# A change to a kernel

A Trainium2 kernel in raw Bass. Each change is traced through the code before it is run; then its result is given, and at the end why.

## The inputs

From the reference program:

~~~python
D_MODEL = 1024
BATCH = 1
SEQ = 256
DEPTH = 2
CTX_LEN = 256
GRID_W = 64
N_BRANCH = 4
BRANCH_W = D_MODEL // 2
RET_HEADS = 4
RET_DH = BRANCH_W // RET_HEADS
RET_CHUNK = 128
SC_KERNEL = 3
CF_KERNEL = 31
ATT_HEADS = 8
ATT_KV_HEADS = 2
ATT_DH = BRANCH_W // ATT_HEADS
ATT_KV_W = ATT_KV_HEADS * ATT_DH
ATT_BLOCK = 128
WINDOW = 128
ROPE_BASE = 10000.0
ROPE_AXIS_FREQS = ATT_DH // 4
EPS = 1e-6
NEG_INF = -1e30
IN_NAMES = ('ret_q', 'ret_k', 'ret_v', 'ret_z',
            'sc_b', 'sc_c', 'sc_x', 'sc_z',
            'cf_glu', 'cf_z',
            'att_q', 'att_k', 'att_v', 'att_z',
            'merge_gates')
IN_SIZES = (BRANCH_W, BRANCH_W, BRANCH_W, BRANCH_W,
            BRANCH_W, BRANCH_W, BRANCH_W, BRANCH_W,
            2 * BRANCH_W, BRANCH_W,
            BRANCH_W, ATT_KV_W, ATT_KV_W, BRANCH_W,
            N_BRANCH * D_MODEL)
IN_TOTAL = sum(IN_SIZES)
N_MIXERS = 2
N_A = (DEPTH + 1) // 2
N_B = DEPTH // 2
D_RNN = D_MODEL
RG_BLOCKS = 4
def setup_inputs(seed=0):
    out = dict(first_inputs(seed))
    for name, value in second_inputs(seed + 1).items():
        if name != "x":
            out[name + "_2"] = value
    return out
def setup_inputs(seed=0):
    import zlib
    import numpy as np
    out = dict(_drawn_inputs(seed))
    spreads = {}
    factors = {'cf_conv_b': 6.894,
     'cf_ln_b': 8.0,
     'att_sink': 8.0,
     'ffn_conv_b_2': 7.082,
     'rg_conv_b_2': 4.303,
     'rg_ba_2': 48.635,
     'rg_bx_2': 22.341,
     'gla_b_alpha_2': 8.0}
    for name, (base, spread) in spreads.items():
        noise = np.random.default_rng([zlib.crc32(name.encode()), seed]).standard_normal(out[name].shape)
        drawn = base * np.exp(spread * noise) if base else spread * noise
        out[name] = jnp.asarray(drawn.astype(out[name].dtype))
    for name, factor in factors.items():
        out[name] = (out[name] * factor).astype(out[name].dtype)
    return out
~~~

## The kernel

This version passes the check below. Parts that the changes do not touch are left out, as marked.

~~~python
from contextlib import ExitStack
import numpy as np
import concourse.bass as bass
from concourse import mybir
F32 = mybir.dt.float32
F32R = mybir.dt.float32r
ACT = mybir.ActivationFunctionType
ALU = mybir.AluOpType
AX_X = mybir.AxisListType.X
P = 128
D = 1024
KT = D // P
S = 256
# ... lines 14 to 32 left out
PARTS = 4
PLAIN = 2
# ... lines 35 to 60 left out
HALF = P // 2
# ... lines 62 to 73 left out
    def does(self, *names):
        self.n += 1
        for name in names:
            assert name not in self.now, name
            self.now[name] = self.n
        return self.sem, 1
    def did(self, name):
        if name in self.now:
            return self.sem, self.now[name]
        return self.sem, (self.known[name] if self.known is not None else 1)
def program(nc, io, counts):
    ctx = ExitStack()
    with ctx:
# ... lines 87 to 92 left out
        vector = Steps(sem("vector_done"), counts["vector"])
        scalar = Steps(sem("scalar_done"), counts["scalar"])
        def emptied(name):
# ... lines 96 to 99 left out
        def used(slab):
# ... lines 101 to 126 left out
        w_hi, w_lo = ([w[:, i] for i in range(PARTS)] for w in w_parts)
# ... lines 128 to 176 left out
        merged = carve(8448, KT, 2 * S)
# ... lines 178 to 181 left out
        def merged_part(l, lo, k):
            if l:
                at = (0, 6400)[k // 4] + OFF + 2 * S * (k % 4) + S * lo
                return arena_r[:, at:at + S]
            if k < 6:
                at = (0, 2304, 6400)[k // 2] + 4 * S * (k % 2) + 2 * S * lo
                return arena_r[:, at:at + 2 * S]
            return (both_lo if lo else both_hi)[:, k, :]
# ... lines 190 to 287 left out
        last_rows = {"rg": PLAIN, "ffn 0": 1, "gla": 1, "ffn 1": 1}
# ... lines 289 to 294 left out
        def row_dev(t):
            return small[:, 10 + t:11 + t]
        def row_inv(t):
            return small[:, 12 + t:13 + t]
# ... lines 299 to 312 left out
        stream, w_units, unit_of = [], [], {}
# ... lines 314 to 331 left out
        def unit_parts(u):
            n, half, _, _, rows = w_units[u]
# ... lines 334 to 463 left out
        def _(pe):
# ... lines 465 to 469 left out
            def open_bank(name):
                n = state_["bank"]
                state_["bank"] += 1
                bank_at[name] = n
                if n >= BANKS:
                    pe.wait_ge(*emptied(order[n - BANKS]))
                order.append(name)
                return psum[n % BANKS]
            order = []
            def keep_clock(n):
                b = state_["bank"]
                if b >= BANKS:
                    pe.wait_ge(*emptied(order[b - BANKS]))
                for _ in range(n):
                    pe.matmul(psum[b % BANKS][:, 0:S], ones, tables[:, 0:S], start=True, stop=True)
            def tile(name, w, c0, rhs, n, free=None):
# ... lines 486 to 489 left out
                m.then_inc(*tensor.does("filled " + name, *([f"used {free}"] if free else [])))
            def unit(name):
# ... lines 492 to 501 left out
            def both_parts(name):
                def ready(k):
                    pe.wait_ge(*scalar.did(f"hi {name}.{k}"))
                    pe.wait_ge(*vector.did(f"lo {name}.{k}"))
                return ready
            def project(name, n, hi=tokens(in_hi), lo=tokens(in_lo), ready=None, tiles=KT, narrow=False):
                if ready:
                    w = unit(name)
                    out = open_bank(name)
                    for k in range(tiles):
                        ready(k)
                        m = three_products(out[:, 0:n], w, k, hi(k, n), lo(k, n), k == 0, k == tiles - 1)
                else:
                    u = unit_of[name]
                    pe.wait_ge(*scalar.did(f"hi {u}"))
                    w = w_hi[u % PARTS], w_lo[u % PARTS], f"used unit {u}"
                    out = open_bank(name)
                    if narrow:
                        pe.matmul(out[0:16, 0:n], w[0][:, 0, 0:16], hi(0, n), start=True, stop=True)
                    for k in range(tiles):
                        pe.matmul(out[:, 0:n], w[0][:, k, :], hi(k, n), start=k == 0, stop=False)
                    for k in range(tiles):
                        pe.matmul(out[:, 0:n], w[0][:, k, :], lo(k, n), start=False, stop=False)
                    pe.wait_ge(*vector.did(f"lo {u}"))
                    for k in range(tiles):
                        m = pe.matmul(out[:, 0:n], w[1][:, k, :], hi(k, n), start=False, stop=k == tiles - 1)
                m.then_inc(*tensor.does("filled " + name, w[2]))
# ... lines 529 to 543 left out
            def turn_tokens(name, src, tiles):
                pe.wait_ge(*scalar.did("rows " + name))
# ... lines 546 to 549 left out
            def mod_rows(p):
# ... lines 551 to 557 left out
                m.then_inc(*tensor.does(f"filled mod row {p}"))
            def mod_cols(p):
                pe.wait_ge(*scalar.did(f"mod row {p}"))
# ... lines 561 to 585 left out
            def start_group(first, second, third, ready):
                opened = {}
                def products(name, k):
                    if name not in opened:
                        opened[name] = unit(name), open_bank(name)
# ... lines 591 to 615 left out
            def sum_all(name, n, tiles):
                out = open_bank(name)
# ... lines 618 to 621 left out
            def added_sums(name, n):
                out = open_bank(name)
# ... lines 624 to 632 left out
            for l in range(2):
# ... lines 634 to 636 left out
                if l == 0:
                    pe.wait_ge(early_landed, 16)
                    def c_row(i):
                        out = open_bank(f"c row {i}")
# ... lines 641 to 643 left out
                        m.then_inc(*tensor.does(f"filled c row {i}"))
# ... lines 645 to 656 left out
                if l == 0:
                    start_group(*todo[:GROUP], both_parts("n1 0"))
                    pe.wait_ge(tables_landed, 16)
                    for name in todo[GROUP:]:
                        project(name, nx)
                else:
# ... lines 663 to 668 left out
                    project_group(todo[:GROUP], LATE_N, both_parts("x1"), *late, before=last_sum)
                    for name in todo[GROUP:LATE_IN]:
                        project(name, LATE_N, *late)
                    for name in todo[LATE_IN:]:
                        project(name, S, ready=both_parts("n1 1") if name == todo[LATE_IN] else None)
                for n in range(BT):
                    project(f"ret_q {l}.{n}", nx)
                for n in range(BT):
                    project(f"ret_k {l}.{n}", 2 * S, ready=both_parts("n1 1 ctx") if l and n == 0 else None)
                for n in range(BT):
                    project(f"ret_v {l}.{n}", 2 * S)
                    if n:
                        turn_tokens(f"ret_v {l}.{n - 1}", act_t[(n - 1) % 2], 2 * ST)
                for n in range(BT):
                    project(f"att_q {l}.{n}", nx)
                    if n == 0:
                        turn_tokens(f"ret_v {l}.{BT - 1}", act_t[(BT - 1) % 2], 2 * ST)
                project(f"att_k {l}", 2 * S)
                project(f"att_v {l}", 2 * S)
                first, in_ret, in_step = side_tiles(l)
                for name in first:
                    project(name, nx)
                    if name == first[0]:
                        turn_tokens(f"att_v {l}", act_t[0], 2 * ST)
                for t in range(ST):
                    out = open_bank(f"kT {l}.{t}")
# ... lines 695 to 698 left out
                for t in range(BT + 1):
                    src = att_q[:, t, 0:S] if t < BT else att_k[:, 0:S]
                    pe.wait_ge(*scalar.did(f"att_q {l}.{t}" if t < BT else f"att_k {l}"))
                    out = open_bank(f"turn {l}.{t}")
# ... lines 703 to 705 left out
                def ret_scores(hd, g):
                    name = f"rs {l}.{hd}.{g}"
                    pe.wait_ge(*scalar.did(f"ret_q {l}.{hd}"))
                    out = open_bank(name)
# ... lines 710 to 713 left out
                def ret_out(hd, g):
# ... lines 715 to 717 left out
                    out = open_bank(name)
# ... lines 719 to 721 left out
                    for t in range(ST):
                        rows = out[:, P * t:P * t + P]
                        for j in range(ST):
                            m = pe.matmul(rows, p_t[:, S * j + P * t:S * j + P * t + P],
                                          ret_v[:, ST * g + j, P * hd:P * hd + P], start=j == 0, stop=g == 1 and j == ST - 1)
                        for d in range(2 if g == 0 else 0):
                            m = pe.matmul(rows, dve_t[hd % 2][:, S * d + P * t:S * d + P * t + P], state[:, hd, d, :],
# ... lines 729 to 732 left out
                for hd in range(HEADS):
                    out = open_bank(f"state {l}.{hd}")
# ... lines 735 to 740 left out
                for n, (hd, g) in enumerate(units):
                    if n:
                        ret_scores(hd, g)
                    if n in in_ret:
                        project(in_ret[n], nx)
# ... lines 746 to 749 left out
                def att_scores(i):
                    g, t, q = att[i]
                    keys = 0 if g == 0 else S
                    for s in range(2):
                        name = f"as {l}.{i}.{s}"
                        rows = slice(64 * s, 64 * s + 64)
                        k_src = att_k if s == t // 2 else att_ks
                        out = open_bank(name)
                        pe.matmul(out[:, 0:2 * S - keys], att_q[rows, t, S * g + P * q:S * g + P * q + P],
                                  k_src[rows, keys:2 * S], start=True, stop=True)\
                            .then_inc(*tensor.does("filled " + name))
                def att_turn(i):
                    g, t, q = att[i]
                    for s in range(2):
                        name = f"at {l}.{i}.{s}"
                        pe.wait_ge(*vector.did(f"att_p {l}.{i}.{s}"))
                        out = open_bank(name)
# ... lines 767 to 769 left out
                def att_out(i):
                    g, t, q = att[i]
                    name = f"ao {l}.{i}"
                    out = open_bank(name)
# ... lines 774 to 781 left out
                def conv_sums():
                    out = open_bank(f"lm {l}")
# ... lines 784 to 791 left out
                for i in range(len(att) + 2):
                    side = in_step[i] if i < len(in_step) else []
                    for name in side[:1]:
                        project(name, nx)
# ... lines 796 to 801 left out
                    for name in side[1:]:
                        project(name, nx)
                    if 1 <= i <= len(att):
                        att_turn(i - 1)
                def heads_turned():
                    for hd in range(HEADS):
                        pe.wait_ge(*vector.did(f"gr {l}.{hd}"))
                        out = open_bank(f"gt {l}.{hd}")
                        for t in range(nx // P):
                            m = pe.transpose(out[:, P * t:P * t + P], ret_o[:, hd, P * t:P * t + P], ident)
                        m.then_inc(*tensor.does(f"filled gt {l}.{hd}"))
                for n in range(BT):
                    project(f"cf_z {l}.{n}", nx)
# ... lines 815 to 820 stand in the diff
                        project(f"gate {l}.{b}.{n}", nx)
                        if n == EARLY_GATES:
                            heads_turned()
                    for i in range(4):
                        for j in range(0 if ahead else 2):
                            project(f"gate {l}.{b}.{2 * i + j}", nx, narrow=bool(l) and i + j == 0)
# ... lines 827 to 835 stand in the diff
                out = open_bank(f"x turned {i}")
                t, h = i // 2, i % 2
                for j in range(4):
                    m = pe.transpose(out[:, P * j:P * j + P], xT[:, 4 * h + j, P * t:P * t + P], ident)
                m.then_inc(*tensor.does(f"filled x turned {i}"))
            def gain_rows(tag):
                pe.wait_ge(*scalar.did(f"row diag {tag}"))
                for i in range(2):
                    out = open_bank(f"gain row {tag}.{i}")
# ... lines 845 to 847 left out
                    m.then_inc(*tensor.does(f"filled gain row {tag}.{i}"))
            def norm_turned(tag, name):
                outs = []
                for t in range(ST):
                    for k in range(KT):
                        if k % 4 == 0:
                            pe.wait_ge(*vector.did(f"x {tag}.{t}.{k // 4}"))
                        if t == 0 and k % 2 == 0:
                            outs.append(open_bank(f"{name} turned {k // 2}"))
# ... lines 857 to 860 left out
                out = open_bank(f"{name} factors")
                for t in range(ST):
                    pe.wait_ge(*vector.did(f"x inv {tag}.{t}"))
# ... lines 864 to 866 left out
            def plain_chunks(tag):
                slabs, outs = [], []
                def products(c, k, t):
                    if c == len(slabs):
                        slabs.append(take(f"w rgo {c}"))
                        outs.append([open_bank(f"rows {tag}.{c}.{i}") for i in range(ST)])
                    m = pe.matmul(outs[c][t][:, 0:2 * P], xc[:, k, P * t:P * t + P], slabs[c][:, k, :],
                                  start=k == 0, stop=k == KT - 1)
                    if k == KT - 1:
                        m.then_inc(*tensor.does(f"filled rows {tag}.{c}.{t}", *([f"used w rgo {c}"] if t == ST - 1 else [])))
# ... lines 877 to 886 left out
            def row_products(out, name, i, part, t, k, start, stop):
                u = unit_of[name] % PARTS
                rows = slice(P * t, P * t + P)
                pe.matmul(out, part(0, k)[:, rows], r_hi[u][:, i, :], start=start, stop=False)
                pe.matmul(out, part(0, k)[:, rows], r_lo[u][:, i, :], start=False, stop=False)
                return pe.matmul(out, part(1, k)[:, rows], r_hi[u][:, i, :], start=False, stop=stop)
            def rows_out(tag, c, groups, part, ready=None, between=None):
                outs = [open_bank(f"rows {tag}.{c}.{t}") for t in range(ST)]
                first, last = groups[0][0][1][0], groups[-1][-1][1][-1]
                for group in groups:
                    for t in range(ST):
                        for name, ks in group:
                            if t == 0:
                                unit(name)
                            for i, k in enumerate(ks):
                                if ready and t == 0:
                                    ready(k)
                                m = row_products(outs[t][:, 0:2 * S], name, i, part, t, k, k == first, k == last)
                            done = [f"filled rows {tag}.{c}.{t}"] if k == last else []
                            if t == ST - 1:
                                done.append(f"used unit {unit_of[name]}")
# ... lines 908 to 914 left out
            def down(l):
                for c in range(2):
                    units = row_units(f"down {l}.{c}.", DOWN_SLABS)
                    rows_out(f"ffn {l}", c, [[u] for u in units[:-PARTS]] + [units[-PARTS:]], ff_part,
                             None if c else both_parts(f"ff {l}"))
            def ffn(l):
                norm_turned("gla" if l else "rg", f"n3 {l}")
                todo = [f"{nm} {l}.{2 * i + j}" for i in range(11) for nm in ("ffg", "ffv") for j in range(2)]
                project_group(todo[:PAIR], S, both_parts(f"n3 {l}"))
                for i, name in enumerate(todo[PAIR:]):
                    project(name, S, narrow=i in (1, 2, 4, 6))
# ... lines 926 to 933 left out
            project_group([f"rgx {n}" for n in range(GROUP)], LATE_N, both_parts("x2"), *late, before=last_sum)
            for n in range(GROUP, KT):
                project(f"rgx {n}", LATE_N, *late)
            for h in range(2):
                for nm in ("rga", "rgx2"):
                    slab = "w rga" if nm == "rga" else "w rgx"
                    w = take(slab)
                    for n in range(4 * h, 4 * h + 4):
                        gblk, j = n // 2, n % 2
                        out = open_bank(f"{nm} {n}")
# ... lines 944 to 947 left out
                        m.then_inc(*tensor.does(f"filled {nm} {n}", *([f"used {slab}"] if n == KT - 1 else [])))
            for n in range(KT):
                project(f"rgg {n}", LATE_N, *late)
# ... lines 951 to 954 left out
            rows_out("rg", PLAIN, [row_units("y rg.2.", BLOCK_SLABS)], y_part, both_parts("rg"))
# ... lines 956 to 960 left out
            z_bank = open_bank("gla z")
            pe.wait_ge(*scalar.did("z hi"))
            pe.wait_ge(*vector.did("z lo"))
            ready = both_parts("n2 1")
# ... lines 965 to 971 left out
            for n in range(PAIR, GROUP):
                project(f"glaq {n}", S)
            pe.wait_ge(*scalar.did("zT"))
            pe.wait_ge(late_landed, 32)
            for hd in range(GLA_H):
                out = open_bank(f"alpha {hd}")
                pe.matmul(out[:, 0:S], wa[:, P * hd:P * hd + P], zT[0:16, :], start=True, stop=True)\
                    .then_inc(*tensor.does(f"filled alpha {hd}"))
            for nm in ("q", "k"):
                for n in range(GROUP if nm == "q" else 0, GLA_H):
                    project(f"gla{nm} {n}", S)
            def project_rows(kind, c, t):
                name = f"{kind} rows {c}.{t}"
                out = open_bank(name)[:, 0:2 * S]
                for u, ks in row_units(f"{kind} {c}.", BLOCK_SLABS):
                    if t == 0:
                        unit(u)
                    for i, k in enumerate(ks):
                        m = row_products(out, u, i, x_part, t, k, k == 0, k == KT - 1)
                    done = ["filled " + name] if k == KT - 1 else []
                    if t == ST - 1:
                        done.append(f"used unit {unit_of[u]}")
# ... lines 994 to 996 left out
            for c in range(PLAIN):
                w = take(f"w glav {c}")
                for t in range(ST):
                    name = f"glav {ST * c + t}"
                    out = open_bank(name)
# ... lines 1002 to 1004 left out
                    m.then_inc(*tensor.does("filled " + name, *([f"used w glav {c}"] if t == ST - 1 else [])))
            for t in range(ST):
                project_rows("glav", 0, t)
            for n in range(GLA_H * ST):
# ... lines 1009 to 1014 left out
                out = open_bank(name)
                for q in range(len(LEVELS)):
                    for h in range(2):
                        c = slice(sl.start + HALF * h, sl.start + HALF * h + HALF)
                        rows = slice(HALF * h, HALF * h + HALF)
                        if q < len(LEVELS) - 1:
                            pe.matmul(out[rows, HALF * q:HALF * q + HALF], lv[:, q, c], lv[:, q, c], start=True, stop=True)
                        else:
                            pe.matmul(out[rows, HALF * q:HALF * q + HALF], gkf[:, c], gqf[:, c], start=True, stop=True)
# ... lines 1024 to 1027 left out
                if t == 1:
                    out = open_bank(f"cross {hd}")
# ... lines 1030 to 1033 left out
            def head_turned(hd):
                pe.wait_ge(*vector.did(f"gla_y {hd}.{ST - 1}"))
                for n in range(2 * hd, 2 * hd + 2):
                    out = open_bank(f"gla turned {n}")
# ... lines 1038 to 1041 left out
            for hd in range(GLA_H):
# ... lines 1043 to 1045 left out
                out = open_bank(f"go {hd}")
# ... lines 1047 to 1064 left out
        def _(sp):
# ... lines 1066 to 1090 left out
            for n, (name, src, _) in enumerate(stream):
# ... lines 1092 to 1113 left out
                if n >= RING:
                    sp.wait_ge(*used(stream[n - RING][0]))
# ... lines 1116 to 1128 left out
            for t in range(ST):
                for h in range(2):
                    sp.wait_ge(*vector.did(f"out row {t}.{h}"))
# ... lines 1132 to 1135 left out
        def _(act):
# ... lines 1137 to 1145 left out
            def split_to(last):
                while fed["n"] <= last:
                    u = fed["n"]
                    act.wait_ge(*landed(w_units[u][0]))
                    if u >= PARTS:
                        act.wait_ge(*tensor.did(f"used unit {u - PARTS}"))
                    src, hi, _ = unit_parts(u)
                    nc.scalar.activation(hi, src, ACT.Copy)\
                        .then_inc(*scalar.does(f"hi {u}"))
                    fed["n"] += 1
# ... lines 1156 to 1168 left out
            def late_evacuate(name, dst, func=ACT.Identity, also=()):
                act.wait_ge(*vector.did("scaled " + name))
                out = bank(name)
                nc.scalar.activation(dst, out[:, 2:LATE_N], func, bias=late_bias(name))\
                    .then_inc(*scalar.does(*also, f"emptied {name}"))
# ... lines 1174 to 1210 left out
            def silu_rows(n):
# ... lines 1212 to 1214 left out
                a.then_inc(*scalar.does(f"c rows {n}"))
# ... lines 1216 to 1229 left out
            for l in range(2):
# ... lines 1231 to 1244 left out
                def first_out(kind, n, late):
                    name = f"{kind} {l}.{n}"
                    freed, to, func, late_func = ("cx", 0, ACT.Copy, ACT.Identity) if kind == "sc_c" \
                        else ("u", 2, ACT.Sigmoid, ACT.Sigmoid)
                    if l == 0:
                        split_to(split_until(name))
                    if n >= 2:
                        act.wait_ge(*vector.did(f"{freed} {l}.{n - 2}"))
                    if late:
                        late_evacuate(name, act_t[to + n % 2][:, 0:nx], late_func, [name])
                    else:
                        evacuate(name, act_t[to + n % 2][:, 0:nx], func, also=[name])
# ... lines 1257 to 1344 left out
                for i in range(len(att) + 1):
                    if i < len(att):
# ... lines 1347 to 1350 left out
                        for s in range(2):
# ... lines 1352 to 1354 left out
                            nc.scalar.activation(exps[o + s][:, 0:n], bank(name)[:, 0:n], ACT.Exp, scale=ATT_SCALE,
                                                 bias=soft_m[:, o + s:o + s + 1], accum_out=soft_s[:, o + s:o + s + 1])\
                                .then_inc(*scalar.does(f"att_e {l}.{i}.{s}", "emptied " + name))
# ... lines 1358 to 1367 left out
                def high_parts(b):
                    for t in range(BT):
                        act.wait_ge(*vector.did(f"branch {l}.{b}.{t}"))
                        nc.scalar.activation(branch_part(l, 0, b, t), branch[b][:, t, 0:nx], ACT.Copy)\
                            .then_inc(*scalar.does(f"hi br {l}.{b}.{t}"))
# ... lines 1373 to 1418 left out
                def merged_high(k):
                    act.wait_ge(*vector.did(f"merged {l}.{MERGE_ORDER[-1]}.{k}"))
                    nc.scalar.activation(merged_part(l, 0, k), merged_tile(l, k), ACT.Copy)\
                        .then_inc(*scalar.does(f"hi merged {l}.{k}"))
# ... lines 1423 to 1437 left out
                for b in MERGE_ORDER[1 if l else 0:]:
                    if b != MERGE_ORDER[0]:
                        act.wait_ge(*tensor.did(f"filled br {l}.{MERGE_ORDER[MERGE_ORDER.index(b) - 1]}.{KT - 1}"))
# ... lines 1441 to 1485 left out
            def row_sum(tag, c, t, n=2 * S):
                if c:
                    act.wait_ge(*scalar.did(f"row sum {tag}.{c - 1}.{t}"))
                sum_squares(bank(f"rows {tag}.{c}.{t}")[:, 0:n], tensor.did(f"filled rows {tag}.{c}.{t}"),
                            act_t[t][:, 0:n], row_sums(t)[:, c:c + 1], f"row sum {tag}.{c}.{t}")
            def x_sum(tag, t):
                if t:
                    act.wait_ge(*scalar.did(f"x sum {tag}.0"))
# ... lines 1494 to 1505 left out
            def gain_diag(tag, n):
                l, q = gain_of[tag]
                nc.scalar.activation(row_diag[:, P * n:P * n + P], ident, ACT.Identity,
                                     scale=gain2[l][:, q, n:n + 1])\
                    .then_inc(*scalar.does(*([f"row diag {tag}"] if n == KT - 1 else [])))
            def gain_out(tag, i):
                evacuate(f"gain row {tag}.{i}", gain_row(tag)[:, 2 * i:2 * i + 2, :], also=[f"gain row {tag}.{i}"])
            def boundary(tag, name, first, gain, factors, shift):
# ... lines 1514 to 1526 left out
                def with_gain(k):
                    act.wait_ge(*tensor.did(f"filled {name} turned {k // 2}"))
                    nc.scalar.activation(pair_tile(k), bank(f"{name} turned {k // 2}")[:, S * (k % 2):S * (k % 2) + S],
                                         ACT.Identity, scale=factors[:, k:k + 1])\
                        .then_inc(*scalar.does(f"raw {name}.{k}", *([f"emptied {name} turned {k // 2}"] if k % 2 else [])))
# ... lines 1532 to 1713 left out
            for hd in range(GLA_H):
                for t in range(ST):
                    i = ST * hd + t
                    act.wait_ge(*tensor.did(f"filled go {hd}"))
                    if i:
                        act.wait_ge(*scalar.did(f"head sum {i - 1}"))
                    nc.scalar.activation(act_t[t][:, 0:S], bank(f"go {hd}")[:, 256 * t:256 * t + 256], ACT.Square,
                                         accum_out=head_sums[:, i:i + 1]).then_inc(*scalar.does(f"head sum {i}"))
            act.wait_ge(*scalar.did("head sum 7"))
# ... lines 1723 to 1739 left out
        def _(dve):
            def step(ins, *names):
                ins.then_inc(*vector.does(*names))
            def after(name):
                dve.wait_ge(*vector.did(name))
# ... lines 1745 to 1787 left out
            def split_to(last):
                while fed["n"] <= last:
                    u = fed["n"]
                    dve.wait_ge(*scalar.did(f"hi {u}"))
                    if u >= PARTS:
                        dve.wait_ge(*tensor.did(f"used unit {u - PARTS}"))
                    src, hi, lo = unit_parts(u)
                    step(nc.vector.tensor_tensor(lo, src, hi.bitcast(F32), ALU.subtract),
                         f"lo {u}", *(["used " + stream[w_units[u][0]][0]] if w_units[u][3] else []))
                    fed["n"] += 1
# ... lines 1798 to 1887 left out
            for l in range(2):
# ... lines 1889 to 1965 left out
                if l == 0:
                    settled()
                    dve.wait_ge(*scalar.did("c2 row"))
# ... lines 1969 to 2047 left out
                def side_in(name):
                    if name.startswith("sc_b"):
                        n = int(name.split(".")[1])
                        filled(name)
                        step(nc.vector.tensor_tensor(s_br[:, n, 0:nx], bank(name)[:, 0:nx], s_br[:, n, 0:nx], ALU.mult),
                             f"sb {l}.{n}", "emptied " + name)
# ... lines 2054 to 2058 left out
                for t in range(ST):
                    name = f"kT {l}.{t}"
                    filled(name)
                    for d in range(2):
                        step(nc.vector.tensor_tensor(k_wt[d][:, t, :, :], bank(name)[:].rearrange("p (h n) -> p h n", h=HEADS),
                                                     bcast(k_decay[:, l, d, t, :], P), ALU.mult),
                             f"k_wt {l}.{t}.{d}", *(["emptied " + name] if d else []))
                settled()
                for t in range(BT + 1):
# ... lines 2068 to 2072 left out
                    step(nc.vector.tensor_tensor(dve_t[t % 2][:, 0:S], bank(name)[:, 0:S], table("sin"), ALU.mult),
                         f"rope0 {l}.{t}", "emptied " + name)
# ... lines 2075 to 2082 left out
                for n, (hd, g) in enumerate(units):
# ... lines 2084 to 2104 left out
                    step(nc.vector.tensor_tensor(dve_t[2 + n % 2][:], bank(name)[:], act_t[2 + hd % 2][:], ALU.mult),
                         f"ret_p {l}.{hd}.{g}", "emptied " + name)
# ... lines 2107 to 2135 left out
                def att_weights(i):
# ... lines 2137 to 2145 left out
                    step(nc.vector.reciprocal(soft_e[:, 4:6], soft_s[:, 4:6]), f"att_d1 {l}.{i}")
# ... lines 2147 to 2152 left out
                def att_store(i):
# ... lines 2154 to 2156 left out
                    step(nc.vector.tensor_copy(att_o[:, t, S * g + P * q:S * g + P * q + P], bank(name)[:, 0:P]),
                         f"att_o {l}.{i}", "emptied " + name)
# ... lines 2159 to 2190 left out
                for t in range(BT):
                    step(nc.vector.scalar_tensor_tensor(f_br[:, t, 0:nx], bank(name)[:, 0:nx], -1.0 / BW,
                                                        f_br[:, t, 0:nx], ALU.mult, ALU.add),
                         f"ld {l}.{t}", *(["emptied " + name] if t == BT - 1 else []))
                split_for(f"cf_z {l}.0")
                split_for(f"cf_z {l}.1")
                def low_parts(b):
                    for t in range(BT):
                        low_part(f"br {l}.{b}.{t}", branch_part(l, 1, b, t), branch[b][:, t, 0:nx],
# ... lines 2200 to 2206 left out
                step(nc.vector.reciprocal(head_stats[3], head_stats[2]), f"rinv gv {l}")
# ... lines 2208 to 2229 left out
                def merged_low(k):
                    low_part(f"merged {l}.{k}", merged_part(l, 1, k), merged_tile(l, k), merged_part(l, 0, k))
                settled()
                m = 0
                for n in range(EARLY_GATES, KT if l else 0):
                    split_for(f"gate {l}.{MERGE_ORDER[0]}.{n}")
                for b in MERGE_ORDER:
                    ahead = bool(l) and b == MERGE_ORDER[0]
                    for n in range(KT):
                        if n == 0 and b != MERGE_ORDER[0]:
# ... lines 2240 to 2246 stand in the diff
                            blocks = mod_plan.get((l, m // 2), [])
                            mod_blocks(blocks[len(blocks) // 2:] if n % 2 else blocks[:len(blocks) // 2])
                            if n % 2 == 0 and not ahead:
                                split_for(f"gate {l}.{b}.{n + 1}")
                            split_for(f"br {l}.{b}.{n}")
                        dve.wait_ge(*scalar.did(f"gate {l}.{m}"))
                        name = f"br {l}.{b}.{n}"
                        filled(name)
                        if b == MERGE_ORDER[0]:
                            step(nc.vector.tensor_tensor(merged_tile(l, n), bank(name)[:, 0:nx], gate_at(l, m),
                                                         ALU.mult), f"gated {l}.{m}", f"merged {l}.{b}.{n}", "emptied " + name)
                        else:
                            if m >= KT + 4:
                                after(f"added {l}.{m - 4}")
                            step(nc.vector.tensor_tensor(dve_t[m % 4][:, 0:nx], bank(name)[:, 0:nx], gate_at(l, m),
                                                         ALU.mult), f"gated {l}.{m}", "emptied " + name)
                            after(f"gated {l}.{m}")
                            after(f"merged {l}.{MERGE_ORDER[MERGE_ORDER.index(b) - 1]}.{n}")
                            step(nc.vector.tensor_tensor(merged_tile(l, n), merged_tile(l, n), dve_t[m % 4][:, 0:nx],
                                                         ALU.add), f"merged {l}.{b}.{n}", f"added {l}.{m}")
                        if b == MERGE_ORDER[-1] and n > 1:
                            merged_low(n - 2)
# ... lines 2269 to 2276 stand in the diff
                after("mod 1.23")
                if l == 0:
                    modulation1(1, 0, KT)
                    shift_low("n1 1", x1_hi, x1_lo, mod1[1][:, 0:KT, 0])
                else:
                    modulation2(0)
                    after("gain2 0")
                    step(nc.vector.tensor_tensor(fin_w2, param("fin_w"), param("fin_w"), ALU.mult))
                    step(nc.vector.tensor_tensor(fin_gain, param("fin_w"), gain2[0][:, 0, :], ALU.mult), "fin_gain")
# ... lines 2286 to 2299 left out
                for n in range(KT):
# ... lines 2301 to 2303 left out
                    for g in groups:
                        sl = slice(S * g, S * g + S)
                        step(nc.vector.scalar_tensor_tensor(xT[:, n, sl], bank(name)[:, sl], mod1[l][:, 16 + n, g:g + 1],
                                                            xT[:, n, sl], ALU.mult, ALU.add),
                             *([] if g else [f"x part {l}.{n}"]),
                             *([f"x out {l}.{n}", "emptied " + name] if g == groups[-1] else []))
                    if n:
                        out_low(n - 1)
                    if l == 0:
                        blocks = mod_plan.get((0, pairs + n // 2), [])
                        mod_blocks(blocks[len(blocks) // 2:] if n % 2 else blocks[:len(blocks) // 2])
                    if n > 1:
# ... lines 2316 to 2329 stand in the diff
                step(nc.vector.tensor_scalar(row_total(t), row_sums(t)[:, 0:1], 1.0 / D, EPS, ALU.mult, ALU.add),
                     *(names if last_rows[tag] == 1 else [f"row part {tag}.{t}"]))
                if last_rows[tag] == 2:
                    dve.wait_ge(*scalar.did(f"row sum {tag}.1.{t}"))
                    after(f"row part {tag}.{t}")
                    step(nc.vector.scalar_tensor_tensor(row_total(t), row_sums(t)[:, 1:2], 1.0 / D, row_total(t),
# ... lines 2336 to 2342 stand in the diff
                if t:
                    after(f"x total {tag}.0")
                step(nc.vector.tensor_tensor_reduce(two(act_t[3]), x_half(t, 1), x_half(t, 1), 1.0 / D, EPS,
                                                    ALU.mult, ALU.add, x_total(t)), f"x total {tag}.{t}")
            def x_totalled(tag, t, last):
                dve.wait_ge(*scalar.did(last))
                step(nc.vector.tensor_reduce(x_total(t), x_sums(t), AX_X, ALU.add), f"x total {tag}.{t}")
            def x_inverse(tag, t):
                dve.wait_ge(*scalar.did(f"x dev {tag}.{t}"))
                step(nc.vector.reciprocal(x_inv(t), x_dev(t)), f"x inv {tag}.{t}")
                after(f"x inv {tag}.{t}")
            def x_added(tag, t, h):
                step(nc.vector.scalar_tensor_tensor(x_half(t, h), y_rows(t)[:, 2 * h:2 * h + 2, :], row_inv(t),
                                                    x_half(t, h), ALU.mult, ALU.add), f"x {tag}.{t}.{h}")
            def boundary(tag, name, l, q, first):
                c = last_rows[tag]
# ... lines 2359 to 2377 left out
                for k in range(KT):
                    dve.wait_ge(*scalar.did(f"raw {name}.{k}"))
                    step(nc.vector.tensor_tensor(pair_tile(k), pair_tile(k), bank(f"{name} factors")[:, 0:S], ALU.mult),
                         f"full {name}.{k}", *([f"emptied {name} factors"] if k == KT - 1 else []))
# ... lines 2382 to 2385 left out
            def row_norm(tag):
                for t in range(ST):
                    row_stored(tag, 1, t)
                    row_inverse(tag, t)
                    for h in range(2):
                        part = y_rows(t)[:, 2 * h:2 * h + 2, :]
                        step(nc.vector.scalar_tensor_tensor(part, part, row_inv(t), x_half(t, h), ALU.mult, ALU.add),
                             f"out row {t}.{h}")
            def ffn(l):
# ... lines 2395 to 2397 left out
                for i in range(11):
                    for nm in ("ffg", "ffv"):
                        for j in range(2):
# ... lines 2401 to 2413 left out
                            step(nc.vector.scalar_tensor_tensor(dst[:, 2:S], src[:, 0:S - 2], fw[:, l, 0, c:c + 1],
                                                                acc[:, 2:S], ALU.mult, ALU.add),
                                 f"conv {name}", f"ff_free {l}.{m}", "emptied " + name)
# ... lines 2417 to 2448 left out
            step(nc.vector.reciprocal(stat2[:, 0:S], stat[:, 0:S]), "rinv n2 0")
# ... lines 2450 to 2459 left out
            for n in range(KT + 2):
# ... lines 2461 to 2466 left out
                split_to(min(unit_of["rgx 0"] + PARTS + n, unit_of["rgx 7"]))
# ... lines 2468 to 2509 left out
            for t in range(ST):
                x_totalled("fin", t, f"fin sum {2 * t + 1}")
# ... lines 2512 to 2532 left out
            for hd in range(GLA_H):
                name = f"alpha {hd}"
                dve.wait_ge(*scalar.did(f"le {hd}"))
                step(nc.vector.tensor_scalar(la[:, hd, :], bank(name)[:, 0:S], param("gla_b")[:, hd:hd + 1], 0.0,
                                             ALU.add, ALU.min), f"la {hd}", "emptied " + name)
# ... lines 2538 to 2571 left out
            for n in range(GLA_H * ST):
# ... lines 2573 to 2586 left out
                for h in range(2):
                    rows = slice(HALF * h, HALF * h + HALF)
# ... lines 2589 to 2643 left out
def shape_tables():
# ... lines 2645 to 2653 left out
    inv = (np.float32(10000.0) ** (-np.arange(freqs, dtype=np.float32) / np.float32(freqs))).astype(np.float32)
    row, col = (i // 64).astype(np.float32), (i % 64).astype(np.float32)
# ... lines 2656 to 2674 left out
def pack_params(a):
# ... lines 2676 to 2679 left out
    def rows(v):
# ... lines 2681 to 2721 left out
~~~

## The check

Each version is built for the chip and then run in the instruction-level simulator with its race detector on. The run must end, and the outputs must be finite and agree with the reference within bounds. A version can fail by a data race, a semaphore race, a deadlock, NaN or inf, wrong values, a read of memory that it has not written, or a refusal by the build. The simulator fills memory that was never written with NaN and refuses most reads of bytes that still belong to an earlier tile.

## Change 1, to the kernel above

~~~diff
--- before.py
+++ after.py
@@ -815,6 +815,22 @@
                 if l == 0:
                     heads_turned()
                 sum_all(f"lv {l}", nx, BT)
+                def first_out():
+                    u = unit_of[f"out {l}.0"]
+                    hi, lo = w_hi[u % PARTS], w_lo[u % PARTS]
+                    pe.wait_ge(*scalar.did(f"hi {u}"))
+                    out = open_bank(f"out {l}.0")
+                    for ks in (range(KT - 2), range(KT - 2, KT)):
+                        for k in ks:
+                            pe.wait_ge(*scalar.did(f"hi merged {l}.{k}"))
+                            pe.matmul(out[:, 0:nx], hi[:, k, :], merged_part(l, 0, k), start=k == 0, stop=False)
+                        for k in ks:
+                            pe.wait_ge(*vector.did(f"lo merged {l}.{k}"))
+                            pe.matmul(out[:, 0:nx], hi[:, k, :], merged_part(l, 1, k), start=False, stop=False)
+                    pe.wait_ge(*vector.did(f"lo {u}"))
+                    for k in range(KT):
+                        m = pe.matmul(out[:, 0:nx], lo[:, k, :], merged_part(l, 0, k), start=False, stop=k == KT - 1)
+                    m.then_inc(*tensor.does(f"filled out {l}.0", f"used unit {u}"))
                 for b in MERGE_ORDER:
                     ahead = bool(l) and b == MERGE_ORDER[0]
                     for n in range(EARLY_GATES, KT if ahead else 0):
@@ -827,9 +843,9 @@
                         for j in range(2):
                             project(f"br {l}.{b}.{2 * i + j}", nx, lambda k, n: branch_part(l, 0, b, k), lambda k, n: branch_part(l, 1, b, k),
                                     None if i or j else both_parts(f"br {l}.{b}"), BT)
-                for n in range(KT):
-                    project(f"out {l}.{n}", nx, lambda k, n: merged_part(l, 0, k), lambda k, n: merged_part(l, 1, k),
-                            None if n else both_parts(f"merged {l}"))
+                first_out()
+                for n in range(1, KT):
+                    project(f"out {l}.{n}", nx, lambda k, n: merged_part(l, 0, k), lambda k, n: merged_part(l, 1, k))
             def turn_x(i):
                 if i == 0:
                     pe.wait_ge(*vector.did(f"x out 1.{KT - 1}"))
@@ -2240,7 +2256,7 @@
                             low_parts(b)
                         ending = b == MERGE_ORDER[-1] and n >= KT - 2
                         if ending:
-                            split_to(unit_of[f"br {l}.{b}.{KT - 1}"] + n - (KT - 2))
+                            split_to(unit_of[f"br {l}.{b}.{KT - 1}"])
                         else:
                             if n % 2 == 0 and not ahead:
                                 split_for(f"gate {l}.{b}.{n}")
@@ -2269,8 +2285,9 @@
                         if ahead and n in (3, 4, 5):
                             later_branch(MERGE_ORDER[n - 2])
                         m += 1
-                for k in (KT - 2, KT - 1):
-                    merged_low(k)
+                merged_low(KT - 2)
+                split_to(unit_of[f"out {l}.0"])
+                merged_low(KT - 1)
                 split_to(unit_of[f"out {l}.1"])
                 if l == 0:
                     mod_blocks(mod_plan[l, pairs - 1])
@@ -2316,14 +2333,18 @@
                         add_out(n - 1)
                 out_low(KT - 1)
             def row_stored(tag, c, t):
-                dve.wait_ge(*scalar.did(f"row sum {tag}.{c}.{t}"))
+                last = c == last_rows[tag]
+                if last:
+                    dve.wait_ge(*tensor.did(f"filled rows {tag}.{c}.{t}"))
+                else:
+                    dve.wait_ge(*scalar.did(f"row sum {tag}.{c}.{t}"))
                 if c == 0 and t == 0:
                     dve.wait_ge(*scalar.did(f"gain row {tag}.1"))
                 at, n = (c, 1) if tag == "rg" and c < PLAIN else (2 * c - 2 if tag == "rg" else 2 * c, 2)
                 step(nc.vector.tensor_tensor(y_rows(t)[:, at:at + n, :],
                                              bank(f"rows {tag}.{c}.{t}")[:, 0:S * n].rearrange("p (a s) -> p a s", a=n),
                                              gain_row(tag)[:, at:at + n, :], ALU.mult),
-                     f"row stored {tag}.{c}.{t}", f"emptied rows {tag}.{c}.{t}")
+                     f"row stored {tag}.{c}.{t}", *([] if last else [f"emptied rows {tag}.{c}.{t}"]))
             def row_totalled(tag, t):
                 dve.wait_ge(*scalar.did(f"row sum {tag}.0.{t}"))
                 names = [f"row total {tag}.{t}"]
@@ -2336,7 +2357,9 @@
                                                         ALU.mult, ALU.add), *names)
             def row_inverse(tag, t):
                 dve.wait_ge(*scalar.did(f"row dev {tag}.{t}"))
-                step(nc.vector.reciprocal(row_inv(t), row_dev(t)), f"row inv {tag}.{t}")
+                after(f"row stored {tag}.{last_rows[tag]}.{t}")
+                step(nc.vector.reciprocal(row_inv(t), row_dev(t)), f"row inv {tag}.{t}",
+                     f"emptied rows {tag}.{last_rows[tag]}.{t}")
                 after(f"row inv {tag}.{t}")
             def x_summed(tag, t):
                 after(f"x {tag}.{t}.1")
~~~

### Trace

1. The hunks, in order.
- H1 (PE): new `first_out()`. It touches bank `out {l}.0`, weight slot `u % PARTS`, `merged_part(l, 0/1, k)`; it waits on `hi {u}`, `lo {u}`, `hi merged`, `lo merged` and increments `filled out {l}.0`, `used unit {u}`.
- H2 (PE): the `out` loop calls `first_out()` and then runs n = 1..7 with no `ready`.
- H3 (DVE): in the last two merge trips `split_to` stops at the unit of `br {l}.{b}.7`.
- H4 (DVE): `split_to(unit_of["out {l}.0"])` moves between `merged_low(6)` and `merged_low(7)`.
- H5 (DVE): `row_stored` for `c == last_rows[tag]` waits on `filled rows` instead of `row sum` and no longer names `emptied rows`.
- H6 (DVE): `row_inverse` waits on `row stored` and takes over `emptied rows {tag}.{last}.{t}`.

2. H1, operands and accumulation. Shapes are those of `project`: `out[:, 0:nx]`, stationary `hi[:, k, :]`, moving `merged_part`, which is 512 wide for l = 0, k < 6 and 256 wide for l = 1. The order is hi×hi k = 0..5, hi×lo k = 0..5, hi×hi k = 6, 7, hi×lo k = 6, 7, lo×hi k = 0..7: 24 matmuls, three products per k. `start=k == 0` stands only on the hi×hi line, and k = 0 occurs only in the first range, so there is one start, on the first matmul. `stop` falls on the 24th. The sum has the same terms in another order.

3. H1, waits. Is any operand read before its writer finishes? `hi` follows `scalar.did(f"hi {u}")`. Each `merged_part(l, 0, k)` follows `hi merged {l}.{k}`, raised by `merged_high`. Each `merged_part(l, 1, k)` follows `lo merged {l}.{k}`, the name that `both_parts(f"merged {l}")` used before. `lo` follows `vector.did(f"lo {u}")`. The increment sits on the last matmul; the Trainium skill, "TensorE: Matmul & The Clock Gate", states that matmuls start and end in program order, so `used unit {u}` covers all 24. The body of `unit` is left out. All four kinds of operand have their wait.

4. H2. Tiles n = 1..7 already had `ready=None`. They follow the sixteen `merged` waits of `first_out` on the PE queue, the same sixteen as before. Closed.

5. H3 and H4, cycle check. Call the unit of `br {l}.{b}.7` U; the old code split U at n = 6 and U + 1 at n = 7, where U + 1 is taken as `out {l}.0` (the unit list is left out). Now n = 6 splits through U and n = 7 does nothing, since `fed["n"] <= last` is false. Then come `merged_low(6)`, the split of U + 1, `merged_low(7)`, the split of U + 2. The split of U + 1 waits on `hi U+1` and `used unit U-3`, both of which it met one trip earlier in the passing order, so a later position only finds them sooner. PE needs `lo U+1` only after `lo merged {l}.7`, and DVE issues it before that step. `hi merged {l}.7` depends on `merged {l}.{last}.7`, which DVE now reaches earlier. PE waits on `hi U+1` and opens the bank at the same place as before. No cycle appears in these lines.

6. H5, which calls change. `last_rows = {"rg": PLAIN, "ffn 0": 1, "gla": 1, "ffn 1": 1}`, so `last` holds for rg at c = 2 and for the others at c = 1. The printed caller is `row_norm`: `row_stored(tag, 1, t)` followed by `row_inverse(tag, t)` for t = 0, 1. The calls in `boundary` are left out, though it sets `c = last_rows[tag]`.

7. H5, the two readers of the bank. ACT's `row_sum` passes `bank(f"rows {tag}.{c}.{t}")[:, 0:n]` with n = 512 and `tensor.did(f"filled rows {tag}.{c}.{t}")` to `sum_squares`, and names the result `row sum {tag}.{c}.{t}`. DVE's `tensor_tensor` reads `bank(f"rows {tag}.{c}.{t}")[:, 0:S * n]`. For c = 1 on an ffn or gla tag, `at, n = 2, 2`; for rg at c = 2 the test `c < PLAIN` fails, so `at = 2`, n = 2. Both give columns 0:512, the whole 2 KiB bank on 128 partitions. `row sum` for the last chunk exists, because the passing code waited on it.

8. Does anything still order these two reads? Before: PE fills, ACT reads and increments `row sum`, DVE waits on it and reads. After: both engines are released by the same `tensor` count, `filled rows {tag}.{c}.{t}`. Run `row_norm` for t = 0: DVE waits `filled rows {tag}.1.0`; the `gain row` wait needs c == 0 and is skipped; the read issues at once. No wait on `scalar` stands between. Earlier DVE waits concern `row sum {tag}.0.{t}`, the other chunk's bank. In the other direction, beside the fill `row_sum` waits only on `row sum {tag}.{c - 1}.{t}`, a scalar count. The wait on `row dev {tag}.0` comes after the read, in `row_inverse`. For t = 1, DVE has passed `row dev {tag}.0`; whether that count lies beyond `row sum {tag}.1.1` depends on ACT lines left out. For t = 0 the printed lines give no edge either way.

9. Is a read against a read a fault? The Trainium skill, "PSUM — Partial Sum Buffer", states that two engines on one bank and quadrant at the same time raise a collision error, ScalarE read with VectorE read included, and that colliding readers mostly get wrong data. The passing code serialises such pairs elsewhere: `dve.wait_ge(*scalar.did(f"le {hd}"))` precedes DVE's read of bank `alpha {hd}`. The removed `row sum` wait played that part here. The two accesses form an unordered PSUM bank conflict between ACT and DVE.

10. H6, release of the bank. `emptied rows {tag}.{last}.{t}` now rides on the reciprocal. That instruction follows `row dev`, which comes out of ACT after the row sums, and follows `row stored` through `after`. PE's refill in `open_bank` is therefore ordered behind both reads. The name is raised once per tag and t, so the `assert name not in self.now` holds, and it remains a vector step. The release comes later than before, but in `row_norm` only by one instruction, and `row dev` was already awaited at that point. `x_added` and the `out row` steps read `y_rows` after `row stored` through the same `after`. The write side is sound; nothing here orders the read in step 8.

11. Weighing. H1 to H4 close on their waits, and H6 guards the refill and the same-engine read of `y_rows`. The remaining fault is H5: DVE's read of the last `rows` bank and ACT's `row_sum` read of that bank share one release and have no semaphore between them. The missing edge is in the code on every schedule, and both engines are freed at the same moment. It would first be met at the rg boundary, bank `rows rg.2.0`, and at the latest in `row_norm`. The forecast is a PSUM bank conflict reported as a data race; a pass would need the detector to accept two engines reading one bank unordered.

Verdict before the run: it fails with a data race (chance of passing: 14 in 100).

### Result

The version failed with a data race.

~~~text
PsumBankConflict: PSUM bank conflict (core 0): Activation READ(bank1) and the earlier DVE READ(bank1) both use PSUM bank 1, partitions 0-31, and nothing orders them: the earlier instruction is DVE instruction #1777 and engine Activation is only synchronized with DVE instructions through #1768.
Prior Instruction I-20083 : DVE TensorTensor wait:S[tensor_done]>=511 out=[dt.float32@arena_set+512:[[18816, 128], [1, 512]]] in=[dt.float32@bank1_set:[[512, 128], [1, 512]], dt.float32@xT_set+1024:[[4096, 128], [512, 2], [1, 256]]] op=AluOpType.mult  update:S[vector_done]++1
Current Instruction I-15057 : ACT Activation wait:S[tensor_done]>=511 out=[dt.float32@work0_set:[[512, 128], [1, 512]], dt.float32@small_set+2:[[256, 128], [1, 1]]] in=[dt.float32@bank1_set:[[512, 128], [1, 512]], 0, 1, 0] func=ActivationFunctionType.Square  update:S[scalar_done]++1
~~~

## Trying a fix

Step 8 found this fault: DVE's TensorTensor and ACT's Square both read bank1 after tensor_done 511. ACT is synchronized with DVE only through #1768, short of #1777. The repair restores the `row sum` wait for the last chunk and keeps the later `emptied rows` release.

~~~diff
--- before.py
+++ after.py
@@ -2335,8 +2335,5 @@
             def row_stored(tag, c, t):
                 last = c == last_rows[tag]
-                if last:
-                    dve.wait_ge(*tensor.did(f"filled rows {tag}.{c}.{t}"))
-                else:
-                    dve.wait_ge(*scalar.did(f"row sum {tag}.{c}.{t}"))
+                dve.wait_ge(*scalar.did(f"row sum {tag}.{c}.{t}"))
                 if c == 0 and t == 0:
                     dve.wait_ge(*scalar.did(f"gain row {tag}.1"))
~~~

DVE's read now follows ACT's completed read of the same bank, for both values of t and every tag. The wait is the one the passing kernel used. The remaining risk is a hidden fault in `first_out`, or a left-out caller that runs `row_inverse` before `row_stored`, where its new `after` could never be met. The printed `row_norm` has the right order, so a pass is likely. Chance of passing: 85 in 100.

The patched version passed the check.

The run confirms that the restored wait orders the two reads, and the patch cures the fault; the patched version was not run on a chip. It gives up the overlap of the last chunk's two reads. `row_inverse` still carries the `emptied rows` release, later than the fault needs: DVE's multiply could raise it again. The pass also answers the forecast's worry about left-out callers of `row_inverse`.

## Why change 1 failed

The deciding rule is in the Trainium skill, "PSUM — Partial Sum Buffer": two engines must not use one bank and quadrant at the same time, read against read included. A chip would be harmed when the reads overlap (not run). In the passing kernel, `dve.wait_ge(*scalar.did(f"row sum {tag}.{c}.{t}"))` put DVE's read behind ACT's, so DVE's own `emptied rows` increment covered both readers.

The trace in hindsight. The forecast before the run was right. Steps 7, 8 and 9 decided it. The result settles step 11's doubt: the detector refuses unordered reads of one bank by two engines. The patched version keeps the `first_out` and `split_to` edits, which supports steps 2 to 5, and the `row_inverse` edits, which supports step 10. Step 5 assumed that U + 1 is `out {l}.0`, and step 10 took `row dev` to follow the row sums; both rest on left-out lines. Step 11's bank `rows rg.2.0` rested on the left-out `boundary` calls, and the message does not name the tag.

To carry over. When a wait before a PSUM read moves from another reader's semaphore to the matmul's semaphore, list every engine that reads that bank and check that each pair of engines sharing a quadrant of it is still ordered, directly or through a chain of waits; ScalarE and VectorE reading one bank and quadrant together collide even though neither writes.
